# A change to a kernel

A Trainium2 kernel in raw Bass for eight cores. Each change is traced through the code before it is run; then its result is given, and at the end why.

## The inputs

From the reference program:

~~~python
D_MODEL = 1024
BATCH = 1
SEQ = 1024
DEPTH = 1
CHUNK = 64
PLE_DIM = 256
EPS = 1e-6
ATT_HEADS = 16
ATT_KV_HEADS = 4
ATT_HEAD_DIM = 64
WINDOW = 128
WINDOW_CHUNKS = WINDOW // CHUNK
REL_BUCKETS = 32
REL_MAX_DIST = 128
SSM_D_INNER = 2 * D_MODEL
SSM_HEAD_DIM = 64
SSM_HEADS = SSM_D_INNER // SSM_HEAD_DIM
SSM_GROUPS = 4
SSM_STATE = 128
SSM_CONV = 4
SSM_CONV_DIM = SSM_D_INNER + 2 * SSM_GROUPS * SSM_STATE
PEER_HEADS = 8
PEER_N_KEYS = 128
PEER_EXPERTS = PEER_N_KEYS * PEER_N_KEYS
PEER_TOPK = 16
PEER_QUERY_DIM = 256
PEER_HALF = PEER_QUERY_DIM // 2
PEER_TOKEN_BLOCK = 128
ATT_Q_W = ATT_HEADS * ATT_HEAD_DIM
ATT_KV_W = ATT_KV_HEADS * ATT_HEAD_DIM
IN_SPLITS = (ATT_Q_W, ATT_KV_W, ATT_KV_W, SSM_D_INNER, SSM_CONV_DIM, SSM_HEADS, D_MODEL, D_MODEL)
IN_WIDTH = sum(IN_SPLITS)
kernel_name = "hybrid_swa_ssd_peer_block"
~~~

The reference program's inputs, by name, type and shape, before any split over the cores:

~~~text
x: float32 [1, 1024, 1024]
p: float32 [1, 1, 1024, 256]
norm_mix_g: float32 [1, 1024]
w_in: float32 [1, 1024, 8736]
q_norm_g: float32 [1, 64]
k_norm_g: float32 [1, 64]
attn_sinks: float32 [1, 16]
rel_bias: float32 [32, 16]
conv_w: float32 [1, 4, 3072]
conv_b: float32 [1, 3072]
dt_bias: float32 [1, 32]
a_log: float32 [1, 32]
d_skip: float32 [1, 32]
ssm_norm_g: float32 [1, 2048]
w_o_attn: float32 [1, 1024, 1024]
w_o_ssm: float32 [1, 2048, 1024]
w_out: float32 [1, 1024, 1024]
norm_ffn_g: float32 [1, 1024]
w_peer_q: float32 [1, 1024, 2048]
peer_sub_keys: float32 [1, 8, 2, 128, 128]
peer_u: float32 [1, 16384, 1024]
peer_v: float32 [1, 16384, 1024]
norm_ple_g: float32 [1, 1024]
w_ple_gate: float32 [1, 1024, 1024]
w_ple: float32 [1, 256, 1024]
~~~

## The kernel

This version passes the check below. Parts that the changes do not touch are left out, as marked.

~~~python
import concourse.bass as bass
import concourse.mybir as mybir
from concourse.bass_utils import run_bass_kernel_spmd
from contextlib import ExitStack
import numpy as np
F32 = mybir.dt.float32
F32R = mybir.dt.float32r
U32 = mybir.dt.uint32
ACT = mybir.ActivationFunctionType
ALU = mybir.AluOpType
AX = mybir.AxisListType
CORES = 8
P = 128
T = 1024
HALF = 512
D = 1024
KD = D // P
BLOCKS = T // P
OWN = BLOCKS - 1
EPS = 1e-6
GROUPS = 4
SSM_HEADS = 32
# ... lines 23 to 41 left out
        self.engine, self.semaphore, self.count = engine, semaphore, 0
    def __call__(self, *instructions):
        for instruction in instructions:
# ... lines 45 to 52 left out
def flat(ap):
    return ap.rearrange("p a b -> p (a b)")
class Constants:
    def __init__(self, nc, ctx):
        self.identity, self.later, self.upto, self.ones = (
            ctx.enter_context(nc.sbuf_tensor("const_" + what, [P, P], F32))[:] for what in ("identity", "later", "upto", "ones"))
class Stream:
    PLACES = 4
    def __init__(self, nc, ctx):
        with nc.sbuf_tensor("split_input", [P, 2, KD, T], F32R) as split_input:
# ... lines 63 to 70 left out
    def load(self, engine, weights, c):
        engine.dma_start(flat(self.place(c)), weights[c * P:(c + 1) * P, :]).then_inc(self.arrived[c % self.PLACES], 16)
# ... lines 73 to 76 left out
    def tile(self, c, t, k):
        at = t * D + k * P
        return self.place(c)[:, at // HALF, at % HALF:at % HALF + P]
Q_HEADS, KV_HEADS, HEAD_DIM = 16, 4, 64
HEADS_PER_KV = Q_HEADS // KV_HEADS
HEAD_ORDER = (0, 2, 1, 3)
HALO = 64
KEYS_SEEN = HALO + P
# ... lines 85 to 87 left out
X_AT = 2 * GROUPS
# ... lines 89 to 95 left out
SPLIT_BEHIND = {0: 2, 1: 5, 4: X_AT} | {n - 2: n for n in range(X_AT + 1, CONV_TILES)}
def prefix_phase(nc, a, const, stream, banks, halo_h, rstd_col, y_own, bias, rel_row_dram):
    name = "prefix"
    ctx = Phase(nc)
    with ctx:
        def sb(what, shape, dt=F32):
            return ctx.enter_context(nc.sbuf_tensor(f"{name}_{what}", shape, dt))
        def ps(what, shape):
            return ctx.enter_context(nc.psum_tensor(f"{name}_{what}", shape, F32))
        def sem(what):
            return ctx.semaphore(f"{name}_{what}")
        two = range(2)
        DEPTH = 4
        h_hi, h_lo = stream.split_input[:, 0, :, :], stream.split_input[:, 1, :, :]
        staging = sb("staging", [P, DEPTH, T])
        decay = staging[:, 0:2, :].rearrange("p b (h t) -> p b h t", h=HEADS_PER_GROUP)
# ... lines 112 to 123 stand in the diff
        rstd = sb("rstd", [P, T])
        padded = sb("padded", [P, T + TAPS - 1])
        square_sum = padded[:, 0:T]
# ... lines 127 to 134 stand in the diff
        onehot, rel_row = flat(causal_cb[0:REL_BUCKETS, :, :])[:, 0:REL_COUNT], flat(c_own[0:Q_HEADS, :, :])[:, 0:REL_COUNT]
        state = sb("state", [P, 2, HALF])
        from_state = sb("from_state", [P, HALF])
        skip = sb("skip", [P, 2, P])
        valid = sb("valid", [P, BLOCKS])
        dt_bias, rate, d_skip = (sb(what, [P, SSM_HEADS]) for what in ("dt_bias", "rate", "d_skip"))
        dt = sb("dt", [P, BLOCKS, SSM_HEADS])
        work = [sb(f"work{k}", [P, BLOCKS, SSM_HEADS]) for k in range(4)]
        step = sb("step", [P, BLOCKS, SSM_HEADS])
        after = sb("after", [P, OWN, SSM_HEADS])
        weight = sb("weight", [P, BLOCKS, SSM_HEADS])
        grown = sb("grown", [P, SSM_HEADS])
        odd_banks = ps("odd_banks", [P, 2, HALF])
        turn = ps("turn", [P, 2, HALF])
        small = ps("small", [P, HALF])
        sums = ps("sums", [P, 4, P])
        turn_blocks = turn[:, :, :].rearrange("p a (c k) -> p (a c) k", k=P)
        raw_in = [sem(f"raw_in{b}") for b in range(RAW)]
        a_in = [sem(f"a_in{b}") for b in range(DEPTH)]
        (gain_in, small_in, wdt_in, taps_in, high, low, product, evacuated, convolved, silued, turned, b_kept, skipped,
         a_high, a_low, squared, added, summed, inverted, rooted, root_made, root_spread, rstd_ready, chain,
# ... lines 156 to 162 stand in the diff
                "root_made", "root_spread", "rstd_ready", "chain", "wdt_high", "wdt_split", "dt_made", "dt_rows_ready",
# ... lines 164 to 178 stand in the diff
        @block.sync
        def _(sp):
            def load(n):
                sp.dma_start(w_raw[:, n % RAW, :], a["w_xbc"][n * P:(n + 1) * P, :]).then_inc(raw_in[n % RAW], 16)
            load(0)
            for k in range(KD):
                if k >= DEPTH:
                    sp.wait_ge(a_low, k - DEPTH + 1)
                    sp.wait_ge(squared, k - DEPTH + 1)
                    sp.wait_ge(halo_made, k - DEPTH + 1)
# ... lines 189 to 191 left out
                if k == 1:
                    sp.dma_start(flat(wdt_raw[:]), a["w_dt"]).then_inc(wdt_in, 16)
# ... lines 194 to 200 left out
            sp.wait_ge(rest_used, 1)
# ... lines 202 to 204 left out
                stream.load(sp, a["w_stream"], c)
        @block.gpsimd
        def _(pool):
# ... lines 208 to 215 stand in the diff
                pool.wait_ge(a_in[k % DEPTH], 16 * (k // DEPTH + 1))
                pool.tensor_scalar(halo_h[:, k, :], staging[:, k % DEPTH, T - HALO_COLS:], gain[:, k:k + 1], None,
                                   ALU.mult).then_inc(halo_made, 1)
                if k == 1:
                    pool.dma_start(taps[:], a["conv"]).then_inc(taps_in, 16)
                    for dst, what in ((dt_bias, "dt_bias"), (rate, "a_log"), (d_skip, "d_skip")):
                        pool.dma_start(dst[:], a[what].partition_broadcast(P)).then_inc(small_in, 16)
                    pool.dma_start(valid[:], a["valid"]).then_inc(small_in, 16)
            pool.wait_ge(row_ready, 1)
# ... lines 225 to 234 stand in the diff
            pool.wait_ge(small_in, 64)
            pool.wait_ge(dt_acted, 1)
            link(pool.tensor_scalar(one_more, small_exp, 1.0, None, ALU.add))
# ... lines 238 to 241 left out
            pool.sem_inc(rounded_ready, 1)
# ... lines 243 to 245 left out
            pool.wait_ge(rounded_inverted, 1)
# ... lines 247 to 258 left out
        def _(pe):
# ... lines 260 to 270 left out
            def multiply_last():
# ... lines 272 to 276 left out
                mm.then_inc(rest_used, 1)
# ... lines 278 to 302 left out
            def sum_squares():
                pe.wait_ge(added, KD - 1)
                for c in range(BLOCKS):
                    mm = pe.matmul(turn[:, 0, c:c + 1], square_sum[:, c * P:(c + 1) * P], const.ones[:, 0:1],
                                   start=True, stop=True)
                mm.then_inc(summed, 1)
            def spread_root():
                pe.wait_ge(root_made, 1)
                for half in two:
                    mm = pe.matmul(turn[:, half, :], const.ones,
                                   diagonal[:, 4 * half:4 * half + 4, :].rearrange("p a b -> p (a b)"),
                                   start=True, stop=True)
                mm.then_inc(root_spread, 1)
            def multiply_dt():
                pe.wait_ge(wdt_split, 1)
# ... lines 318 to 327 stand in the diff
                if is_c(n):
                    pe.wait_ge(raw_in[n % RAW], 16 * (n // RAW + 1))
                    pe.wait_ge(halo_made, KD)
# ... lines 331 to 334 left out
                    return
                pe.wait_ge(low, order(n) + 1)
                for k in range(KD):
# ... lines 338 to 348 stand in the diff
                mm.then_inc(turned, 1)
# ... lines 350 to 357 stand in the diff
                earlier = OWN * SSM_HEADS
                pe.matmul(small[:, 0:earlier], const.later, flat(step[:, 0:OWN, :]), start=True, stop=False)
                pe.matmul(small[:, 0:earlier], const.ones, flat(after[:]), start=False, stop=True)
                pe.matmul(small[:, earlier:earlier + SSM_HEADS], const.upto, step[:, OWN, :],
                          start=True, stop=True).then_inc(steps_summed, 1)
            def multiply_cb():
                pe.wait_ge(silued, X_AT)
                for g in range(GROUPS):
                    mm = pe.matmul(sums[:, g, :], b_own[:, g, :], c_own[:, g, :], start=True, stop=True)
# ... lines 367 to 378 left out
            def sum_tile(j):
# ... lines 380 to 385 left out
                for c in range(OWN):
                    pe.matmul(sums[:, slot, :], b_nat[:, c, g, :], x_scaled[:, j % 2, c, :],
                                   start=(c == 0), stop=(c == OWN - 1))
                pe.wait_ge(decay_ready, 2 * g + 2)
                for h in two:
                    mm = pe.matmul(sums[:, 2 + slot, 64 * h:64 * h + 64],
# ... lines 392 to 394 left out
            def read_state(g):
                pe.wait_ge(state_kept, TILES_PER_GROUP * (g + 1))
                pe.wait_ge(segments_read, min(2 * g + 4, 2 * GROUPS))
                pe.matmul(small[:, :], c_own[:, g, :], state[:, g % 2, :], start=True, stop=True).then_inc(off_made, 1)
            def raise_clock():
                pe.wait_ge(ones_made, 1)
                for _ in range(WARM_UP):
                    pe.matmul(turn[:, 0, 0:P], const.ones, const.ones, start=True, stop=True)
# ... lines 403 to 421 stand in the diff
                elif n == CONV_TILES - 1:
                    multiply_last()
                elif n == CONV_TILES:
                    keys_and_values(0)
                elif n == CONV_TILES + 1:
# ... lines 427 to 431 left out
                if X_AT <= n - 1 < CONV_TILES:
                    turn_tile(n - 1)
                if n == X_AT:
                    sum_steps()
                    multiply_cb()
                if X_AT <= n - 2 < CONV_TILES:
# ... lines 438 to 445 left out
        def _(act):
            def split(n):
# ... lines 448 to 450 left out
                act.activation(w_hi[:, order(n) % 2, :], w_raw[:, n % RAW, :], ACT.Copy).then_inc(high, 1)
            def start():
                split(0)
                act.wait_ge(gain_in, 16)
                for k in range(KD):
                    act.wait_ge(a_in[k % DEPTH], 16 * (k // DEPTH + 1))
                    part, g = staging[:, k % DEPTH, :], gain[:, k:k + 1]
                    act.activation(h_hi[:, k, :], part, ACT.Copy, scale=g).then_inc(a_high, 1)
                    if k >= 3:
                        act.wait_ge(added, k - 2)
                    act.activation(square_sum if k == 0 else square[:, k % 2, :], part, ACT.Square).then_inc(squared, 1)
# ... lines 462 to 481 stand in the diff
                if n >= X_AT:
                    act.activation(tile, tile, ACT.Silu).then_inc(silued, 1)
                    return
                act.activation(tile, tile, ACT.Silu).then_inc(silued, 1)
                act.wait_ge(silued, n + 1)
                act.activation(b_own[:, TILES[n][1], :], tile[:, OWN * P:], ACT.Copy)
            def keep_b(n):
                act.wait_ge(turned, order(n) + 1)
                act.activation(b_nat[:, :, TILES[n][1], :], turn_blocks[:, 0:OWN, :], ACT.Copy).then_inc(b_kept, 1)
# ... lines 491 to 498 left out
            def decays():
                act.wait_ge(steps_summed, 1)
                act.activation(flat(weight[:, 0:OWN, :]), small[:, 0:OWN * SSM_HEADS], ACT.Exp)
                act.activation(grown[:], small[:, OWN * SSM_HEADS:BLOCKS * SSM_HEADS], ACT.Exp).then_inc(decays_out, 1)
            def segment_decays(g, r):
# ... lines 504 to 508 left out
                act.activation(decay[:, g % 2, 4 * r:4 * r + 4, :], small[:, :].rearrange("p (h t) -> p h t", h=4),
                               ACT.Exp).then_inc(segments_read, 1)
            def keep_state(j):
                g, k = divmod(j, TILES_PER_GROUP)
                act.wait_ge(within_made, j + 1)
                if k == 0 and g >= 2:
# ... lines 515 to 521 stand in the diff
                for b in TURN_B.get(n, ()):
                    keep_b(b)
                if n == X_AT:
                    decays()
# ... lines 526 to 531 left out
                g, r = divmod(n - X_AT, TILES_PER_GROUP)
                if 0 <= g < GROUPS and r < 2:
                    segment_decays(g, r)
                if X_AT <= n - 2 < CONV_TILES:
                    keep_state(n - 2 - X_AT)
        @block.vector
        def _(dve):
            link = Links(dve, chain)
            def split(n):
                dve.wait_ge(high, order(n) + 1)
                dve.tensor_tensor(w_lo[:, order(n) % 2, :], w_raw[:, n % RAW, :], w_hi[:, order(n) % 2, :].bitcast(F32),
                                  ALU.subtract).then_inc(low, 1)
            def split_input():
                dve.wait_ge(gain_in, 16)
                for k in range(KD):
                    dve.wait_ge(a_high, k + 1)
                    dve.scalar_tensor_tensor(out=h_lo[:, k, :], in0=staging[:, k % DEPTH, :], scalar=gain[:, k:k + 1],
                                             in1=h_hi[:, k, :].bitcast(F32), op0=ALU.mult, op1=ALU.subtract
                                             ).then_inc(a_low, 1)
                    if k >= 1:
# ... lines 552 to 554 left out
                        dve.tensor_tensor(square_sum, square_sum, square[:, k % 2, :], ALU.add).then_inc(added, 1)
# ... lines 556 to 559 left out
            def norm():
                dve.wait_ge(summed, 1)
                link(dve.tensor_scalar(mean[:], turn[:, 0, 0:BLOCKS], 1.0 / D, EPS, ALU.mult, ALU.add))
                dve.reciprocal(aux[:], mean[:]).then_inc(inverted, 1)
                dve.wait_ge(rooted, 1)
                refine_root(dve, link, mean[:], rstd_col[:], aux[:])
                shape = [P, BLOCKS, P]
                dve.wait_ge(const_in, 80)
                dve.tensor_tensor(diagonal, const.identity.unsqueeze(1).to_broadcast(shape),
                                  rstd_col[:].unsqueeze(2).to_broadcast(shape), ALU.mult).then_inc(root_made, 1)
            def evacuate(n):
                dve.wait_ge(product, n + 1)
                cols = C_COLS if is_c(n) else T
                place = padded_c[:] if is_c(n) else padded[:, TAPS - 1:]
                link(dve.tensor_tensor(place, bank(n)[:, 0:cols], rstd[:, T - cols:], ALU.mult))
                dve.sem_inc(evacuated, 1)
            def convolve(n):
# ... lines 577 to 592 left out
                    if k < TAPS - 2:
                        link(ins)
                ins.then_inc(convolved, 1)
# ... lines 596 to 603 stand in the diff
                dve.wait_ge(dt_turned, 1)
                link(dve.tensor_tensor(raw_dt, small[:, 0:BLOCKS * SSM_HEADS].rearrange("p (c h) -> p c h", h=SSM_HEADS),
                                       dt_bias[:].unsqueeze(1).to_broadcast(STEPS), ALU.add))
                link(dve.scalar_tensor_tensor(out=small_exp, in0=raw_dt, scalar=-1.0, in1=raw_dt, op0=ALU.mult, op1=ALU.max))
                dve.sem_inc(dt_asked, 1)
            def invert_rounded():
                dve.wait_ge(rounded_ready, 1)
                dve.reciprocal(step[:], step[:]).then_inc(rounded_inverted, 1)
# ... lines 612 to 615 left out
            def mask_cb():
                dve.wait_ge(cb_made, 1)
                dve.tensor_tensor(causal_cb[:], sums[:, :, :], const.upto.unsqueeze(1).to_broadcast([P, GROUPS, P]),
# ... lines 619 to 627 left out
            def weigh_decay(g):
                for r in two:
                    dve.wait_ge(segments_read, 2 * g + r + 1)
                    part = decay[:, g % 2, 4 * r:4 * r + 4, :]
                    dve.tensor_tensor(part, part, causal_cb[:, g:g + 1, :].to_broadcast([P, 4, P]),
                                      ALU.mult).then_inc(decay_ready, 1)
            def scale_x(j):
                dve.wait_ge(turned, order(X_AT + j) + 1)
# ... lines 636 to 650 left out
            def add_state(g):
                dve.wait_ge(off_made, g + 1)
                heads = slice(HEADS_PER_GROUP * g, HEADS_PER_GROUP * (g + 1))
                shape = [P, HEADS_PER_GROUP, 64]
                link(dve.tensor_tensor(from_state[:].rearrange("p (h d) -> p h d", d=64),
                                       small[:, :].rearrange("p (h d) -> p h d", d=64),
# ... lines 657 to 659 left out
                out = y_own[:, g * HALF:(g + 1) * HALF]
                dve.tensor_tensor(out, out, from_state[:], ALU.add)
            def make_rel_row():
                dve.wait_ge(row_made, 1)
                dve.tensor_copy(rel_row, small[0:Q_HEADS, 0:REL_COUNT]).then_inc(row_ready, 1)
            dve.memset(const.ones, 1.0).then_inc(ones_made, 1)
# ... lines 666 to 672 stand in the diff
            dve.wait_ge(rstd_ready, 1)
            for n in range(CONV_TILES + 3):
                if n < CONV_TILES:
# ... lines 676 to 684 left out
                if n == X_AT - 1:
                    dve.wait_ge(steps_ready, 1)
                    spread_steps(0)
                if n == X_AT:
# ... lines 689 to 702 left out
NORMED = Q_HEADS + 2 * KV_HEADS
Q_TILES = Q_HEADS * HEAD_DIM // P
# ... lines 705 to 715 left out
TOP = 16
# ... lines 717 to 719 left out
class ExpertInputs:
    def __init__(self, nc, ctx, halo_h):
        def sb(what, shape):
            return ctx.enter_context(nc.sbuf_tensor("experts_" + what, shape, F32))
# ... lines 724 to 728 left out
    def load(self, engine, a):
# ... lines 730 to 732 left out
        for dst, source in loads:
            engine.dma_start(dst[:], source).then_inc(self.arrived, 16)
        self.all = 16 * (len(loads) + 1)
    def load_embedding(self, engine, a):
        engine.dma_start(flat(self.w_ple), a["w_ple"]).then_inc(self.arrived, 16)
def mix_phase(nc, a, const, stream, banks, experts, halo_h, rstd_col, y, bias, x1, mixed, x_t):
    name = "mix"
    ctx = Phase(nc)
    with ctx:
        def sb(what, shape, dt=F32):
            return ctx.enter_context(nc.sbuf_tensor(f"{name}_{what}", shape, dt))
        def ps(what, shape):
            return ctx.enter_context(nc.psum_tensor(f"{name}_{what}", shape, F32))
        def sem(what):
            return ctx.semaphore(f"{name}_{what}")
# ... lines 748 to 750 left out
        q_t, k_t = sb("q_t", [P, Q_TILES, P]), sb("k_t", [P, 4, 2 * P])
        qk, square = sb("qk", [P, NORMED, HEAD_DIM]), sb("square", [P, NORMED * HEAD_DIM])
# ... lines 753 to 761 left out
        attended_hi, attended_lo = (sb(what, [P, Q_TILES, P], F32R) for what in ("attended_hi", "attended_lo"))
# ... lines 763 to 776 left out
        o_acc = ps("o_acc", [P, 2, 2, P])
        turn = ps("turn", [P, 4, P])
# ... lines 779 to 802 left out
        def turn_bank(r):
            b = TURN_BANK[r]
            if b == 0:
                return turn[:, :, :]
            if b <= 2:
                return t_acc[:, b - 1, :, :]
            if b == 3:
                return o_acc[:, :, :, :].rearrange("p a b c -> p (a b) c")
            return s_acc[:, 2 * (b - 4):2 * (b - 3), :].rearrange("p a (b c) -> p (a b) c", c=P)
# ... lines 812 to 815 left out
        def _(sp):
            sp.dma_start(sink[:], a["attn_sinks"].partition_broadcast(P)).then_inc(small_in, 16)
            for dst, what in ((qk_gain, "qk_norm_g"), (y_gain, "ssm_norm_g")):
                sp.dma_start(dst[:], a[what]).then_inc(small_in, 16)
# ... lines 820 to 830 left out
        def _(pe):
# ... lines 832 to 845 left out
            def output_split(o, blocks):
# ... lines 847 to 849 left out
                hi, lo = {"q": (own_hi, own_lo), "z": (own_hi, own_lo), "gs": (own_hi, own_lo), "ga": (own_hi, own_lo), "os": (y_hi, y_lo), "oa": (attended_hi, attended_lo), "out": (mixed_hi, mixed_lo)}[kind]
# ... lines 851 to 966 left out
        def _(act):
            own = rstd_col[:, OWN:OWN + 1]
            def take(o):
# ... lines 970 to 973 left out
                if kind == "kv":
                    root = rstd_col[:, OWN - 1 + o:OWN + o]
                    at = Q_HEADS + KV_HEADS * o
                    act.activation(flat(qk[:, at:at + KV_HEADS, :]), source[:, 0:HALF // 2], ACT.Copy, scale=root)
                    act.activation(v[:, o, :], source[:, HALF // 2:], ACT.Copy, scale=root).then_inc(act_taken, 1)
                elif kind == "q":
                    heads = flat(qk[:, 8 * (o - 2):8 * (o - 1), :])
                    act.activation(heads, source, ACT.Copy, scale=own).then_inc(act_taken, 1)
                elif kind == "z":
                    act.activation(z[:, (o - 4) * HALF:(o - 3) * HALF], source, ACT.Silu, scale=own).then_inc(act_taken, 1)
                else:
                    branch_of, half = divmod(o - 8, 2)
                    act.activation(gates[:, branch_of, half * HALF:(half + 1) * HALF], source, ACT.Sigmoid,
                                   scale=own).then_inc(act_taken, 1)
            def norm_qk():
                act.wait_ge(act_taken, 4)
                act.activation(square[:], flat(qk[:]), ACT.Square).then_inc(qk_squared, 1)
                act.wait_ge(qk_inverted, 1)
                act.activation(head_root[:], head_aux[:], ACT.Sqrt).then_inc(qk_rooted, 1)
# ... lines 993 to 999 stand in the diff
                    act.activation(k_t[:, :, at:at + P], turn_bank(r), ACT.Copy,
                                   scale=qk_gain[:, 1:2]).then_inc(turn_kept, 1)
                elif r < QK_ROUNDS + Y_ROUNDS:
                    for n in range(4):
                        j = 4 * (r - QK_ROUNDS) + n
                        ins = act.activation(y_hi[:, j, :], turn_bank(r)[:, n, :], ACT.Copy, scale=y_gain[:, j:j + 1])
                    ins.then_inc(high_kept, 1)
                else:
                    at = 4 * (r - QK_ROUNDS - Y_ROUNDS)
                    act.activation(mixed_hi[:, at:at + 4, :], turn_bank(r), ACT.Copy).then_inc(high_kept, 1)
            def split(c):
# ... lines 1011 to 1014 left out
                elif c == 12:
# ... lines 1016 to 1021 left out
                for half in range(2):
                    act.activation(high_part(c, half), stream.place(c)[:, HALVES[half], :], ACT.Copy).then_inc(high_made, 1)
            def split_own():
                act.activation(own_hi, halo_h[:, :, P:], ACT.Copy).then_inc(own_high, 1)
# ... lines 1026 to 1036 left out
            def keep_probs(s):
# ... lines 1038 to 1040 left out
                act.activation(prob_t[:, :, :, :], t_acc[:, :, :, :], ACT.Copy).then_inc(probs_kept, 1)
            def square_y():
                for g in range(GROUPS):
                    act.wait_ge(gated, g + 1)
                    part = slice(g * HALF, (g + 1) * HALF)
# ... lines 1046 to 1092 left out
        def _(dve):
# ... lines 1094 to 1113 left out
            def tops(s):
# ... lines 1115 to 1118 left out
                dve.scalar_tensor_tensor(out=score[:, b, :, :], in0=s_acc[:, :, 0:KEYS_SEEN], scalar=HEAD_DIM ** -0.5,
                                         in1=bias[:, heads, :], op0=ALU.mult, op1=ALU.add).then_inc(scaled, 1)
# ... lines 1121 to 1124 left out
                dve.tensor_tensor(sink_gap[:, b, :], sink[:, heads], top[:, b, :], ALU.subtract).then_inc(topped, 1)
            def normalise(s):
# ... lines 1127 to 1130 left out
                dve.tensor_tensor(prob[:, b, :, HALO:], prob[:, b, :, HALO:],
                                  inverse[:, b, :].unsqueeze(2).to_broadcast([P, 4, KEYS_SEEN]),
                                  ALU.mult).then_inc(probs_ready, 1)
# ... lines 1134 to 1141 stand in the diff
                if r < QK_ROUNDS + Y_ROUNDS:
                    for n in range(4):
                        j = 4 * (r - QK_ROUNDS) + n
                        ins = dve.scalar_tensor_tensor(out=y_lo[:, j, :], in0=turn_bank(r)[:, n, :], scalar=y_gain[:, j:j + 1],
                                                       in1=y_hi[:, j, :].bitcast(F32), op0=ALU.mult, op1=ALU.subtract)
                else:
                    at = 4 * (r - QK_ROUNDS - Y_ROUNDS)
                    ins = dve.tensor_tensor(mixed_lo[:, at:at + 4, :], turn_bank(r), mixed_hi[:, at:at + 4, :].bitcast(F32),
                                            ALU.subtract)
                ins.then_inc(turn_kept, 1)
            def split(c, halves=(0, 1)):
                for i in halves:
                    half = HALVES[i]
                    dve.wait_ge(high_made, 2 * SPLITS.index(c) + i + 1)
                    dve.tensor_tensor(stream.rest(c)[:, half, :], stream.place(c)[:, half, :],
                                      high_part(c, i).bitcast(F32), ALU.subtract).then_inc(rest_made, 1)
            def split_own():
                dve.wait_ge(own_high, 1)
                dve.tensor_tensor(own_lo, halo_h[:, :, P:], own_hi.bitcast(F32), ALU.subtract).then_inc(own_split, 1)
            def gate_y(g):
                dve.wait_ge(act_taken, 5 + g)
                part = slice(g * HALF, (g + 1) * HALF)
                dve.tensor_tensor(y[:, part], y[:, part], z[:, part], ALU.mult).then_inc(gated, 1)
            def norm_y():
# ... lines 1166 to 1170 left out
                for g in range(GROUPS):
                    part = slice(g * HALF, (g + 1) * HALF)
                    dve.tensor_scalar(y[:, part], y[:, part], y_root[:, g:g + 1], None, ALU.mult).then_inc(y_normed, 1)
            def take(o):
                dve.wait_ge(product, made(o))
                kind, half = OUTPUTS[o][0], o % 2
                part = slice(half * HALF, (half + 1) * HALF)
                if kind == "os":
                    dve.wait_ge(act_taken, 10)
                    dve.tensor_tensor(branch[:, part], banks[:, o % 2, :], gates[:, 0, part], ALU.mult).then_inc(dve_taken, 1)
                elif kind == "oa":
# ... lines 1182 to 1184 left out
                    dve.tensor_tensor(mixed[:, part], mixed[:, part], branch[:, part], ALU.add).then_inc(mixed_ready, 1)
                else:
                    dve.wait_ge(x_own_in, 16)
                    dve.tensor_tensor(x1[:, part], banks[:, o % 2, :], x_own[:, part], ALU.add).then_inc(x1_made, 1)
# ... lines 1189 to 1246 left out
def peer_phase(nc, a, const, stream, gate_acc, experts, x1, x_t, x_parts, x2, out_dram, stored):
    name = "peer"
    ctx = Phase(nc)
    with ctx:
        def sb(what, shape, dt=F32):
            return ctx.enter_context(nc.sbuf_tensor(f"{name}_{what}", shape, dt))
        def ps(what, shape):
            return ctx.enter_context(nc.psum_tensor(f"{name}_{what}", shape, F32))
        def sem(what):
            return ctx.semaphore(f"{name}_{what}")
        two = range(2)
        RING, QUAD, DIAGONALS = 8, 4, 4
# ... lines 1259 to 1261 left out
        rows = sb("rows", [P, RING, 2 * D])
# ... lines 1263 to 1270 left out
        place, part = sb("place", [P, TOP], U32), sb("part", [P, 2, TOP], U32)
# ... lines 1272 to 1283 left out
        turn = ps("turn", [P, KD, P])
# ... lines 1285 to 1395 left out
        def _(act):
# ... lines 1397 to 1403 left out
            for head in range(PEER_HEADS):
# ... lines 1405 to 1407 left out
                act.activation(query[:, head % 2, :, :], query_acc[:, head % 2, :, :], ACT.Copy).then_inc(query_kept, 1)
# ... lines 1409 to 1413 left out
            for n, slots in enumerate(ROUNDS):
                first, end = slots[0], slots[-1] + 1
                if first == 2 * TOP:
                    act.wait_ge(ple_made, 1)
                    act.activation(ple[:], flat(gate_acc[:, :, :]), ACT.Copy).then_inc(ple_kept, 1)
# ... lines 1419 to 1431 left out
                if n in PIECES:
# ... lines 1433 to 1436 left out
                    act.activation(gate_high[half][:, blocks, :], stream.place(GATE_CHUNK + half)[:, blocks, :],
                                   ACT.Copy).then_inc(gate_split, 1)
            for part in two:
                blocks = slice(part * KD // 2, (part + 1) * KD // 2)
                act.wait_ge(turn_kept, part + 1)
                act.activation(x_hi[:, blocks, :], x_t[:, blocks, :], ACT.Copy).then_inc(x_high, 1)
# ... lines 1443 to 1454 left out
        def _(dve):
# ... lines 1456 to 1526 left out
            for n, slots in enumerate(ROUNDS):
# ... lines 1528 to 1533 left out
                if n in PIECES:
# ... lines 1535 to 1537 left out
                    dve.tensor_tensor(stream.rest(GATE_CHUNK + half)[:, blocks, :], stream.place(GATE_CHUNK + half)[:, blocks, :],
                                      gate_high[half][:, blocks, :].bitcast(F32), ALU.subtract).then_inc(gate_rest, 1)
# ... lines 1540 to 1545 left out
            for half in two:
# ... lines 1547 to 1549 left out
                dve.tensor_tensor(x_t[:, blocks, :], turn[:, blocks, :], gains, ALU.mult).then_inc(turn_kept, 1)
            for half in two:
                blocks = slice(half * KD // 2, (half + 1) * KD // 2)
                dve.wait_ge(x_high, half + 1)
                dve.tensor_tensor(x_lo[:, blocks, :], x_t[:, blocks, :], x_hi[:, blocks, :].bitcast(F32), ALU.subtract
# ... lines 1555 to 1561 left out
            for half in two:
                part_cols = slice(half * HALF, (half + 1) * HALF)
                dve.wait_ge(opened, half + 1)
                dve.wait_ge(ple_kept, 1)
                link(dve.tensor_tensor(gated[:, part_cols], gated[:, part_cols], ple[:, part_cols], ALU.mult))
                dve.tensor_tensor(gated[:, part_cols], gated[:, part_cols], x2[:, part_cols], ALU.add).then_inc(finished, 1)
NEGATIVE = -1e30
# ... lines 1569 to 1575 stand in the diff
    rel = np.arange(REL_COUNT) - (REL_COUNT - P)
    near = np.abs(rel)
    far = 8 + sum((rel * rel >= 64 * 2 ** q).astype(np.int64) for q in range(1, 8))
    bucket = np.where(rel > 0, 16, 0) + np.where(near < 8, near, far)
    c["bucket_onehot"] = (np.arange(REL_BUCKETS)[:, None] == bucket[None, :]).astype(np.float32)
    c["count"] = np.broadcast_to(np.arange(TOP, dtype=np.float32), (P, TOP)).copy()
    return c
def core_constants(core):
    at = np.arange(P)
# ... lines 1585 to 1591 stand in the diff
        def sb(what, shape):
            return ctx.enter_context(nc.sbuf_tensor(what, shape, F32))
        const = Constants(nc, ctx)
# ... lines 1595 to 1601 left out
        bias = sb("bias", [P, Q_HEADS, KEYS_SEEN])
        banks = ctx.enter_context(nc.psum_tensor("banks", [P, 2, HALF], F32))
        prefix_phase(nc, a, const, stream, banks, halo_h, rstd_col, y, bias, rel_row)
        experts, x_t = ExpertInputs(nc, ctx, halo_h), sb("x_t", [P, KD, P])
        mix_phase(nc, a, const, stream, banks, experts, halo_h, rstd_col, y, bias, x1, x2, x_t)
# ... lines 1607 to 1620 left out
def shared_arrays(i):
    one = {k: v[0] for k, v in i.items() if k != "rel_bias"}
# ... lines 1623 to 1630 left out
    return {
# ... lines 1632 to 1643 left out
        "qk_norm_g": np.stack([np.tile(one["q_norm_g"], 2), np.tile(one["k_norm_g"], 2)], axis=1),
# ... lines 1645 to 1672 left out
~~~

## The check

Each version is built for the chip and then run in the instruction-level simulator with its race detector on. The run must end, and the outputs must be finite and agree with the reference within bounds. A version can fail by a data race, a semaphore race, a deadlock, NaN or inf, wrong values, a read of memory that it has not written, or a refusal by the build. The simulator fills memory that was never written with NaN and refuses most reads of bytes that still belong to an earlier tile. The race detector takes semaphore waits and drains, with what follows from them, as order. Queue order serves between TensorE's matmuls and transposes, except in the row-tile case below; on another engine it does not order a compute instruction's write after an earlier compute instruction's read, whatever the distance. It also counts as data races, when nothing orders them, two engines on one PSUM bank and 32-partition quadrant, reads included; two matmuls from different row tiles of one tiling mode into one bank and quadrant; and two Pool instructions in which different Q7 cores both read or both write the same 16 partitions, the cores being counted from each operand's start partition. A wait on an engine's compute instruction covers its earlier compute instructions. Most reads of SBUF or PSUM bytes last written under another tensor's name are refused, padding included.

## Change 1, to the kernel above

~~~diff
--- before.py
+++ after.py
@@ -112,12 +112,12 @@
         x_scaled = staging[:, 2:4, :].rearrange("p b (c k) -> p b c k", c=BLOCKS)
         RAW = 3
         w_raw, w_hi, w_lo = sb("w_raw", [P, RAW, D]), sb("w_hi", [P, 2, D], F32R), sb("w_lo", [P, 2, D], F32R)
-        wdt_raw, wdt_hi, wdt_lo = (sb("wdt_" + what, [P, KD, SSM_HEADS], dt)
-                                   for what, dt in (("raw", F32), ("hi", F32R), ("lo", F32R)))
+        wdt_raw, wdt_parts = sb("wdt_raw", [P, KD, SSM_HEADS]), sb("wdt_parts", [P, KD, 2 * SSM_HEADS], F32R)
+        wdt_hi, wdt_lo = wdt_parts[:, :, 0:SSM_HEADS], wdt_parts[:, :, SSM_HEADS:]
         square = sb("square", [P, 2, T])
         steps_in = square[:, 0, :].rearrange("p (h t) -> p h t", h=HEADS_PER_GROUP)
         diagonal = square[:, 0, :].rearrange("p (c t) -> p c t", t=P)
-        dt_rows = square[0:SSM_HEADS, 1, :]
+        dt_rows = square[0:2 * SSM_HEADS, 1, :]
         gain = sb("gain", [P, KD])
         taps = sb("taps", [P, CONV_TILES, TAPS + 1])
         mean, aux = sb("mean", [P, BLOCKS]), sb("aux", [P, BLOCKS])
@@ -127,8 +127,7 @@
         padded_c = sb("padded_c", [P, C_COLS])
         conv = sb("conv", [P, 3, T])
         b_nat = sb("b_nat", [P, OWN, GROUPS, P])
-        bias_rev = b_nat[:].rearrange("p c g n -> p (c g n)")[:, 0:Q_HEADS * KEYS_SEEN].rearrange("p (h k) -> p h k", h=Q_HEADS)
-        mask, flip = sb("mask", [P, KEYS_SEEN]), sb("flip", [P, P])
+        mask, fold = sb("mask", [P, KEYS_SEEN]), sb("fold", [2 * SSM_HEADS, SSM_HEADS])
         rel_bias = sb("rel_bias", [REL_BUCKETS, Q_HEADS])
         b_own, c_own = sb("b_own", [P, GROUPS, P]), sb("c_own", [P, GROUPS, P])
         causal_cb = sb("causal_cb", [P, GROUPS, P])
@@ -156,7 +155,7 @@
          wdt_high, wdt_split, dt_made, dt_rows_ready, dt_turned, dt_asked, dt_acted, steps_ready, steps_summed, decays_out,
          weight_ready, cb_made, cb_ready, steps_spread, segments_made, segments_read, decay_ready, x_ready,
          state_kept, within_made, y_started, off_made, off_added, rel_small_in, const_in, row_made, row_ready, row_stored, rel_in,
-         flipped, bias_out, halo_made, rest_used, ones_made, pool_chain, rounded_ready, rounded_inverted) = (
+         halo_made, rest_used, ones_made, pool_chain, rounded_ready, rounded_inverted) = (
             sem(s) for s in (
                 "gain_in", "small_in", "wdt_in", "taps_in", "high", "low", "product", "evacuated", "convolved", "silued",
                 "turned", "b_kept", "skipped", "a_high", "a_low", "squared", "added", "summed", "inverted", "rooted",
@@ -164,15 +163,13 @@
                 "dt_turned", "dt_asked", "dt_acted", "steps_ready", "steps_summed", "decays_out", "weight_ready", "cb_made",
                 "cb_ready", "steps_spread", "segments_made", "segments_read", "decay_ready", "x_ready",
                 "state_kept", "within_made", "y_started", "off_made", "off_added", "rel_small_in", "const_in", "row_made", "row_ready",
-                "row_stored", "rel_in", "flipped", "bias_out", "halo_made", "rest_used", "ones_made", "pool_chain", "rounded_ready", "rounded_inverted"))
+                "row_stored", "rel_in", "halo_made", "rest_used", "ones_made", "pool_chain", "rounded_ready", "rounded_inverted"))
         STEPS = [P, BLOCKS, SSM_HEADS]
         raw_dt, small_exp, one_more, log = (w[:] for w in work)
         def is_c(n):
             return TILES[n][0] == "c"
         def order(n):
             return SPLIT.index(n)
-        def flipped_pair(n):
-            return turn[:, n % 2, 0:2 * KEYS_SEEN]
         def bank(n):
             return flat((odd_banks if n % 2 else banks)[:, :, :])
         block = ctx.enter_context(nc.Block())
@@ -208,8 +205,8 @@
             pool.dma_start(gain[:], a["norm_mix_g"]).then_inc(gain_in, 16)
             for dst, what in ((rel_bias[:], "rel_bias"), (onehot, "bucket_onehot")):
                 pool.dma_start(dst, a[what]).then_inc(rel_small_in, 16)
-            for dst, what in ((const.identity, "identity"), (const.later, "later"), (const.upto, "upto"), (flip[:], "flip"),
-                              (mask[:], "band_mask")):
+            for dst, what in ((const.identity, "identity"), (const.later, "later"), (const.upto, "upto"),
+                              (fold[:], "fold"), (mask[:], "band_mask")):
                 pool.dma_start(dst, a[what]).then_inc(const_in, 16)
             pool.wait_ge(gain_in, 16)
             for k in range(KD):
@@ -225,10 +222,9 @@
             pool.dma_start(rel_row_dram, rel_row).then_inc(row_stored, 16)
             pool.wait_ge(row_stored, 16)
             toeplitz = bass.AP(rel_row_dram.tensor, 0, [[1, P], [REL_COUNT, Q_HEADS], [1, KEYS_SEEN]])
-            pool.dma_start(bias_rev, toeplitz).then_inc(rel_in, 16)
+            pool.dma_start(bias[:], toeplitz).then_inc(rel_in, 16)
             pool.wait_ge(rel_in, 16)
             pool.wait_ge(const_in, 80)
-            pool.wait_ge(bias_out, Q_HEADS // 2)
             pool.tensor_tensor(bias[:], bias[:], mask[:].unsqueeze(1).to_broadcast([P, Q_HEADS, KEYS_SEEN]), ALU.add)
             link = Links(pool, pool_chain)
             rounded, lost = step[:], dt[:]
@@ -318,10 +314,11 @@
                 for k in range(KD):
                     if k == KD // 4:
                         spread_root()
-                    for n_pass, (w, h) in enumerate(((wdt_hi, h_hi), (wdt_hi, h_lo), (wdt_lo, h_hi))):
-                        for half, out in enumerate((small[0:SSM_HEADS, :], flat(sums[0:SSM_HEADS, :, :]))):
-                            mm = pe.matmul(out, w[:, k, :], h[:, k, half * HALF:(half + 1) * HALF],
-                                           start=(k == 0 and n_pass == 0), stop=(k == KD - 1 and n_pass == 2))
+                    parts = ((2 * SSM_HEADS, h_hi), (SSM_HEADS, h_lo))
+                    for n_pass, (rows, h) in enumerate(parts if k < KD - 1 else parts[::-1]):
+                        for half, out in enumerate((small[0:rows, :], flat(sums[0:rows, :, :]))):
+                            mm = pe.matmul(out, wdt_parts[:, k, 0:rows], h[:, k, half * HALF:(half + 1) * HALF],
+                                           start=(k == 0 and n_pass == 0), stop=(k == KD - 1 and n_pass == 1))
                 mm.then_inc(dt_made, 1)
             def multiply(n):
                 pe.wait_ge(evacuated, n - 1)
@@ -338,11 +335,9 @@
                     multiply_input(n, k)
             def turn_tile(n):
                 pe.wait_ge(silued, n + 1)
-                if n == 0:
-                    pe.wait_ge(bias_out, Q_HEADS // 2)
-                elif n <= X_AT:
+                if 0 < n <= X_AT:
                     pe.wait_ge(b_kept, order(n))
-                else:
+                elif n > X_AT:
                     pe.wait_ge(skipped, n - X_AT)
                 for c in range(BLOCKS):
                     mm = pe.transpose(turn_blocks[:, c, :], conv[:, n % 3, c * P:(c + 1) * P], const.identity)
@@ -350,8 +345,8 @@
             def turn_dt():
                 pe.wait_ge(dt_rows_ready, 1)
                 for c in range(BLOCKS):
-                    mm = pe.transpose(small[:, c * SSM_HEADS:(c + 1) * SSM_HEADS], dt_rows[:, c * P:(c + 1) * P],
-                                      const.identity[0:SSM_HEADS, 0:SSM_HEADS])
+                    mm = pe.matmul(small[:, c * SSM_HEADS:(c + 1) * SSM_HEADS], dt_rows[:, c * P:(c + 1) * P], fold[:],
+                                   start=True, stop=True)
                 mm.then_inc(dt_turned, 1)
             def sum_steps():
                 pe.wait_ge(steps_ready, 1)
@@ -403,19 +398,9 @@
             def rel_rows():
                 pe.wait_ge(rel_small_in, 32)
                 pe.matmul(small[0:Q_HEADS, 0:REL_COUNT], rel_bias[:], onehot, start=True, stop=True).then_inc(row_made, 1)
-            def flip_bias():
-                pe.wait_ge(rel_in, 16)
-                pe.wait_ge(const_in, 80)
-                pe.wait_ge(rstd_ready, 1)
-                for n in range(Q_HEADS // 2):
-                    if n >= 2:
-                        pe.wait_ge(bias_out, n - 1)
-                    pe.matmul(flipped_pair(n), flip[:], flat(bias_rev[:, 2 * n:2 * n + 2, :]),
-                              start=True, stop=True).then_inc(flipped, 1)
             raise_clock()
             multiply_as_it_comes()
             multiply_dt()
-            flip_bias()
             for n in range(2, CONV_TILES + 3):
                 if n < CONV_TILES - 1:
                     multiply(n)
@@ -462,20 +447,16 @@
                     if k == 1:
                         split(1)
                 act.wait_ge(wdt_in, 16)
-                act.activation(wdt_hi[:], wdt_raw[:], ACT.Copy).then_inc(wdt_high, 1)
+                act.activation(wdt_hi, wdt_raw[:], ACT.Copy).then_inc(wdt_high, 1)
                 act.wait_ge(inverted, 1)
                 act.activation(rstd_col[:], aux[:], ACT.Sqrt).then_inc(rooted, 1)
                 act.wait_ge(root_spread, 1)
                 act.activation(rstd[:], flat(turn[:, :, :]), ACT.Copy).then_inc(rstd_ready, 1)
                 split(2)
-            def keep_bias():
-                for n in range(Q_HEADS // 2):
-                    act.wait_ge(flipped, n + 1)
-                    act.activation(bias[:, 2 * n:2 * n + 2, :], flipped_pair(n).rearrange("p (a b) -> p a b", a=2),
-                                   ACT.Copy).then_inc(bias_out, 1)
             def silu(n):
                 act.wait_ge(convolved, n + 1)
                 if is_c(n):
+                    act.wait_ge(row_stored, 16)
                     act.activation(c_own[:, TILES[n][1], :], conv[:, n % 3, 0:P], ACT.Silu).then_inc(silued, 1)
                     return
                 tile = conv[:, n % 3, :]
@@ -515,7 +496,6 @@
                     act.wait_ge(off_made, g - 1)
                 act.activation(state[:, g % 2, k * P:(k + 1) * P], sums[:, j % 2, :], ACT.Copy).then_inc(state_kept, 1)
             start()
-            keep_bias()
             for n in range(CONV_TILES + 2):
                 if n > 0 and n in SPLIT_BEHIND:
                     split(SPLIT_BEHIND[n])
@@ -596,8 +576,9 @@
                 dve.wait_ge(convolved, n + 1)
             def keep_dt_rows():
                 dve.wait_ge(dt_made, 1)
-                dve.tensor_tensor(dt_rows[:, 0:HALF], small[0:SSM_HEADS, :], rstd[0:SSM_HEADS, 0:HALF], ALU.mult)
-                dve.tensor_tensor(dt_rows[:, HALF:], flat(sums[0:SSM_HEADS, :, :]), rstd[0:SSM_HEADS, HALF:],
+                rows = slice(0, 2 * SSM_HEADS)
+                dve.tensor_tensor(dt_rows[:, 0:HALF], small[rows, :], rstd[rows, 0:HALF], ALU.mult)
+                dve.tensor_tensor(dt_rows[:, HALF:], flat(sums[rows, :, :]), rstd[rows, HALF:],
                                   ALU.mult).then_inc(dt_rows_ready, 1)
             def ask_exps():
                 dve.wait_ge(small_in, 64)
@@ -666,7 +647,7 @@
             split(0)
             split_input()
             dve.wait_ge(wdt_high, 1)
-            dve.tensor_tensor(wdt_lo[:], wdt_raw[:], wdt_hi[:].bitcast(F32), ALU.subtract).then_inc(wdt_split, 1)
+            dve.tensor_tensor(wdt_lo, wdt_raw[:], wdt_hi.bitcast(F32), ALU.subtract).then_inc(wdt_split, 1)
             norm()
             dve.memset(padded[:, 0:TAPS - 1], 0.0)
             dve.wait_ge(taps_in, 16)
@@ -993,7 +974,7 @@
             def keep_round(r):
                 act.wait_ge(turned, r + 1)
                 if r < 2:
-                    act.activation(q_t[:, 4 * r:4 * r + 4, :], turn_bank(r), ACT.Copy,
+                    act.activation(q_t[:, 4 * r:4 * r + 4, ::-1], turn_bank(r), ACT.Copy,
                                    scale=qk_gain[:, 0:1]).then_inc(turn_kept, 1)
                 elif r < QK_ROUNDS:
                     at = (r - 2) * P
@@ -1134,8 +1115,9 @@
             def drain(s):
                 dve.wait_ge(summed_up, s + 1)
                 tiles = slice(2 * s, 2 * s + 2)
-                link(dve.tensor_copy(attended_hi[:, tiles, :], o_acc[:, s % 2, :, :]))
-                dve.tensor_tensor(attended_lo[:, tiles, :], o_acc[:, s % 2, :, :], attended_hi[:, tiles, :].bitcast(F32),
+                forward = o_acc[:, s % 2, :, ::-1]
+                link(dve.tensor_copy(attended_hi[:, tiles, :], forward))
+                dve.tensor_tensor(attended_lo[:, tiles, :], forward, attended_hi[:, tiles, :].bitcast(F32),
                                   ALU.subtract).then_inc(drained, 1)
             def keep_rest(r):
                 dve.wait_ge(high_kept, r - QK_ROUNDS + 1)
@@ -1569,7 +1551,7 @@
 def shape_constants():
     c = {}
     c["identity"] = np.eye(P, dtype=np.float32)
-    c["flip"] = np.ascontiguousarray(c["identity"][::-1])
+    c["fold"] = np.tile(np.eye(SSM_HEADS, dtype=np.float32), (2, 1))
     at = np.arange(P)
     c["later"] = (at[:, None] > at[None, :]).astype(np.float32)
     c["upto"] = (at[:, None] <= at[None, :]).astype(np.float32)
@@ -1585,7 +1567,7 @@
     age = np.arange(KEYS_SEEN)[None, :] // HALO - (at // HALO)[:, None]
     seen = ((age == 0) | (age == 1)) & ((core > 0) | (np.arange(KEYS_SEEN)[None, :] >= HALO))
     valid = np.broadcast_to(np.arange(BLOCKS)[None, :] >= OWN - core, (P, BLOCKS))
-    return {"band_mask": np.where(seen, 0.0, NEGATIVE).astype(np.float32), "valid": valid.astype(np.float32)}
+    return {"band_mask": np.where(seen, 0.0, NEGATIVE).astype(np.float32)[::-1], "valid": valid.astype(np.float32)}
 def build_layer(nc, a, out):
     rel_row = nc.dram_tensor("scratch_rel_row", (Q_HEADS, REL_COUNT), F32, kind="Internal").ap()
     with ExitStack() as ctx:
~~~

### Trace

1. The diff, in order.
- `wdt_hi` and `wdt_lo` become slices of one F32R tensor `wdt_parts` [P, 8, 64]. `dt_rows` grows to `square[0:64, 1, :]`.
- `bias_rev` (the alias on `b_nat`) and `flip` go. `fold` [64, 32] comes.
- Semaphores `flipped` and `bias_out` go, and so does `flipped_pair`.
- Pool loads `fold` under `const_in`, sends the toeplitz DMA into `bias`, and drops its `bias_out` wait.
- `multiply_dt` does two passes per k, with 64 and 32 output rows. `turn_tile(0)` loses a wait. `turn_dt` becomes matmuls against `fold`.
- `flip_bias` and `keep_bias` go. `silu` gains `act.wait_ge(row_stored, 16)` for c tiles.
- `keep_dt_rows` handles 64 rows. The `wdt_lo` subtraction uses slices.
- Mix: `q_t` is written with `::-1`, and `o_acc` is read with `::-1`. Host side: `fold` is added and `band_mask` is reversed by rows.

2. `wdt_parts` writes. ACT writes `wdt_hi` (columns 0..31 of each k) and increments `wdt_high`. DVE waits for it, writes `wdt_lo` (columns 32..63) and increments `wdt_split`. PE waits `wdt_split` 1, which follows both writers. All 64 columns are written before the read, under one name and as F32R.

3. `multiply_dt` accumulation, k=0. Pass 0 has rows=64, `h_hi`, start=True on `small[0:64]` and on `sums[0:64]`: quadrants 0 and 1 of each bank are cleared and written. Pass 1 has rows=32, `h_lo`, start=False, and adds into partitions 0..31. k=3: 64 then 32, both adding. k=7: the order is reversed, so `h_lo` with 32 rows has n_pass 0 and no start (k is not 0), then `h_hi` with 64 rows and stop=True. Does any start clear a running sum? Only k=0 pass 0 has one in these two banks, and `spread_root` at k=2 writes `turn`. Rows 0..31 hold hi·hi + hi·lo, rows 32..63 hold lo·hi: the same three products as before.

4. Is `small` free when this starts? `rel_rows` wrote it, and DVE's `make_rel_row` reads it. The call site is left out. The 16 rows written earlier lie in partitions 0..31, which the former version overwrote as well. Partitions 32..63 of `small` have no earlier user in the printed lines. For `sums` no earlier user is printed either.

5. `dt_rows` on 64 partitions. `square[:, 1, :]` was written by ACT at k=7 and read by DVE's add, which increments `added`. DVE's `wdt_split` comes later in its stream, PE waits on it, and `keep_dt_rows` waits `dt_made`. A wait on an engine's compute instruction covers its earlier compute instructions, so the add's read is complete. ACT's square is ordered too, because the add has consumed it. `rstd[0:64]` is valid on every row: `spread_root` multiplies by all-ones, so all 128 partitions hold the value, and DVE waits `rstd_ready` before its tile loop. Each `tensor_tensor` has one PSUM input, as the Trainium skill's PSUM page requires of VectorE.

6. `turn_dt`. The stationary operand is `dt_rows[:, c*128:...]` [64, 128], the moving one `fold` [64, 32], the output [128, 32] at columns 32c. For c=0..7 that is 256 fp32 columns, inside one 2 KiB bank. Each matmul has start=True, and clearing bits leaves the data of earlier c alone (PSUM page of the Trainium skill). `fold[j, h]` is 1 for j=h and j=h+32, so the output is row h plus row h+32, the intended sum. The output overwrites the `small` that DVE read, after `dt_rows_ready`. All eight use the same row position at partition 0, so no two different row tiles meet.

7. Who orders the `fold` load before PE's read, now that `pe.wait_ge(const_in, 80)` went with `flip_bias`? The DMAs are identity, later, upto, fold, mask: 5 x 16 = 80. DVE's `norm` has `dve.wait_ge(const_in, 80)` before `root_made`, and `spread_root` has `pe.wait_ge(root_made, 1)`. That runs inside `multiply_dt`, before any transpose, `turn_dt` or `sum_steps`. The identity, `later` and `upto` are covered by the same chain.

8. The second wait gone from PE is `rstd_ready`. ACT reads `turn` to make `rstd`; the next printed PE write of `turn` is `turn_tile(0)`, which waits `silued` 1. `silu(0)` comes after the rstd copy on ACT, so the wait covers it. The c multiplications use `banks` and `odd_banks`, not `turn`.

9. The third is `rel_in`, which ordered everything after the row DMA. `rel_row` lies in `c_own[0:16]`; the DMA to DRAM reads it, and ACT's silu of a c tile writes `c_own`. The new `act.wait_ge(row_stored, 16)` stands before that write. DVE's write of `rel_row` precedes `row_ready`, then Pool, then the DMA, so it is ordered too. Can it hang? `row_stored` needs only Pool's halo loop and `row_ready`, neither of which depends on silu. Both waiters ask for the full 16 of one DMA.

10. `b_nat` is no longer read as `bias_rev`, so ACT's `keep_b` has no earlier reader. The `b_kept` test now reads `if 0 < n <= X_AT`; tile 0 has no earlier `turned` evacuation to wait for. `onehot` in `causal_cb` is read by PE's `rel_rows` and overwritten by DVE after `cb_made`, a later PE product.

11. Staging: Pool's halo read against ACT's `decay` write. The order comes from PE's `wait_ge(halo_made, KD)` in a c multiplication, then product, evacuation, `convolved` and ACT.

12. `bias`: the DMA writes [128, 16, 192] from DRAM, and Pool waits `rel_in` 16 and `const_in` 80 before adding `mask` in place. Each Q7 core stays on its own partitions. No other engine now writes `bias` in this phase. DRAM order: `row_stored` 16 precedes the read. The largest index is 127+191=318, with REL_COUNT 319 implied by the row layout, so it is in bounds.

13. Is the reversal consistent? The old bias[q] was row[127-q+k]; the new partition p holds row[p+k], that is query 127-p. `band_mask` rows are reversed the same way. `q_t` is written with its query axis reversed, so scores on partition p belong to query 127-p. `sink` is per head and broadcast; softmax is per partition. `prob_t` and `o_acc` then carry reversed queries on the free axis, and `forward = o_acc[:, s % 2, :, ::-1]` restores it for both `attended_hi` and `attended_lo`. Keys and values keep their order. The score and probability matmuls are left out; the printed lines treat queries uniformly.

14. Are the negative steps legal? The Trainium skill's VectorE pages allow step -1 and describe signed steps; the partition dim is untouched. ACT writes SBUF, DVE reads PSUM as fp32. Whether the builder's slicing accepts `::-1` is not printed. The host's `[::-1]` gives a negative-stride view of `band_mask`, where the old `flip` was made contiguous; how it is handed over is left out too.

15. Space: `wdt_parts` equals the two former tensors (2048 bytes per partition), and `fold` takes 128 bytes where `flip` took 512. The total falls.

16. Weighing. No fault is met. The riskiest accesses are ACT's write of `c_own` over the row still being stored, closed by `act.wait_ge(row_stored, 16)`, and PE's read of `fold`, closed by `const_in` 80 through `root_made`. The remaining doubt is the handling of the reversed slices. The forecast is that the version passes.

Verdict before the run: it passes the check (chance of passing: 84 in 100).

### Result

The version passed the check. It also gave the right result on a Trainium2 chip.

## Why change 1 passed

A near version failed with a data race:

~~~text
PsumBankConflict: PSUM bank conflict (core 0): PE WRITE(prefix_small) and the earlier PE WRITE(prefix_small) both use PSUM bank 6, partitions 0-31, and nothing orders them: the earlier instruction is PE instruction #212 and engine PE is only synchronized with PE instructions through #163. PSUM collision: two Tensor Engine matmuls from different row tiles (stationary operands at SBUF partitions 0 and 32, tiling mode 32x128) write the same PSUM bank quadrant (partitions 0-127 and 0-127) without ordering. The PE array runs different row tiles of one tiling mode concurrently; on trn2 this is NRT error 1004 (PSUM_COLLISION) at 4 or more fp32 columns per matmul and silently wrong sums at 1-2 colum [cut]
~~~

From that version to this one (the hunks that bear on the fault; one other is left out):

~~~diff
--- before.py
+++ after.py
@@ -128,5 +128,5 @@
         conv = sb("conv", [P, 3, T])
         b_nat = sb("b_nat", [P, OWN, GROUPS, P])
-        mask = sb("mask", [P, KEYS_SEEN])
+        mask, fold = sb("mask", [P, KEYS_SEEN]), sb("fold", [2 * SSM_HEADS, SSM_HEADS])
         rel_bias = sb("rel_bias", [REL_BUCKETS, Q_HEADS])
         b_own, c_own = sb("b_own", [P, GROUPS, P]), sb("c_own", [P, GROUPS, P])
@@ -207,5 +207,5 @@
                 pool.dma_start(dst, a[what]).then_inc(rel_small_in, 16)
             for dst, what in ((const.identity, "identity"), (const.later, "later"), (const.upto, "upto"),
-                              (mask[:], "band_mask")):
+                              (fold[:], "fold"), (mask[:], "band_mask")):
                 pool.dma_start(dst, a[what]).then_inc(const_in, 16)
             pool.wait_ge(gain_in, 16)
@@ -225,5 +225,5 @@
             pool.dma_start(bias[:], toeplitz).then_inc(rel_in, 16)
             pool.wait_ge(rel_in, 16)
-            pool.wait_ge(const_in, 64)
+            pool.wait_ge(const_in, 80)
             pool.tensor_tensor(bias[:], bias[:], mask[:].unsqueeze(1).to_broadcast([P, Q_HEADS, KEYS_SEEN]), ALU.add)
             link = Links(pool, pool_chain)
@@ -346,8 +346,6 @@
                 pe.wait_ge(dt_rows_ready, 1)
                 for c in range(BLOCKS):
-                    for part in two:
-                        rows = slice(part * SSM_HEADS, (part + 1) * SSM_HEADS)
-                        mm = pe.matmul(small[:, c * SSM_HEADS:(c + 1) * SSM_HEADS], dt_rows[rows, c * P:(c + 1) * P],
-                                       const.identity[rows, rows], start=(part == 0), stop=(part == 1))
+                    mm = pe.matmul(small[:, c * SSM_HEADS:(c + 1) * SSM_HEADS], dt_rows[:, c * P:(c + 1) * P], fold[:],
+                                   start=True, stop=True)
                 mm.then_inc(dt_turned, 1)
             def sum_steps():
@@ -546,5 +545,5 @@
                 refine_root(dve, link, mean[:], rstd_col[:], aux[:])
                 shape = [P, BLOCKS, P]
-                dve.wait_ge(const_in, 64)
+                dve.wait_ge(const_in, 80)
                 dve.tensor_tensor(diagonal, const.identity.unsqueeze(1).to_broadcast(shape),
                                   rstd_col[:].unsqueeze(2).to_broadcast(shape), ALU.mult).then_inc(root_made, 1)
@@ -1553,4 +1552,5 @@
     c = {}
     c["identity"] = np.eye(P, dtype=np.float32)
+    c["fold"] = np.tile(np.eye(SSM_HEADS, dtype=np.float32), (2, 1))
     at = np.arange(P)
     c["later"] = (at[:, None] > at[None, :]).astype(np.float32)
~~~

The easiest place to break was `turn_dt`. It must add the hi and lo row groups of `dt_rows`, and one PSUM bank receives all of that. This version gives the sum to the contraction: `dt_rows[:, c * P:(c + 1) * P]` has 64 partitions starting at 0, and `fold[:]` (two stacked 32x32 identities) adds row h to row h+32 inside one matmul. The eight outputs fill 8 x 32 = 256 fp32 columns of `small`, all from the same row tile, so TensorE queue order serves.

The near version instead looped `for part in two`, using `dt_rows[rows, ...]` at partitions 0 and 32 and accumulating both into the same columns. Its message names that situation: `prefix_small`, bank 6, "stationary operands at SBUF partitions 0 and 32, tiling mode 32x128", no ordering. The rule, given by the message and by the Trainium skill's PSUM page, is that different row tiles of one tiling mode may not write one bank and quadrant unordered. At 32 columns per matmul, that is error 1004 on the chip.

The new operand is loaded in time: five DMAs give 5 x 16 = 80, DVE has `dve.wait_ge(const_in, 80)` before `root_made`, and PE waits for `root_made` before `turn_dt`. The added `act.wait_ge(row_stored, 16)` guards a separate overwrite of `c_own`; its absence alone was not run.

The trace in hindsight. Step 6 decided it: it found one K=64 matmul per block, all at row position 0, so no two row tiles meet in `small`. Step 16 ranked `c_own` and the `fold` load as riskiest instead, though the near run failed on what step 6 had closed. Steps 4, 13 and 14 rested partly on left-out lines: the `rel_rows` call site, the score and probability matmuls, the handling of `::-1`. In step 12 the REL_COUNT of 319 is inferred; it agrees with `rel`, whose zero sits at REL_COUNT - 128 = 191. The result settles that the build takes the reversed slices, that the host's reversed `band_mask` is usable, and, by the chip run, that the reversal gives right values there.

To carry over. When TensorE is made to sum row groups of one tensor, check each stationary operand's start partition and height: groups at partitions 0 and 32 accumulated into one PSUM bank and quadrant are unordered row tiles, while one taller matmul from partition 0 is not.
